# A change to a kernel

A Trainium2 kernel in raw Bass. Each change is traced through the code before it is run; then its result is given, and at the end why.

## The inputs

From the reference program:

~~~python
D_MODEL = 1024
BATCH = 1
SEQ = 512
DEPTH = 1
DEC_BATCH = 8
DEC_SEQ = 16
PAST_LEN = 256
CHUNK = 64
Q_BLOCK = 128
ROPE_THETA = 10000.0
EPS = 1e-6
RET_HEADS = 4
RET_DK = D_MODEL // RET_HEADS
RET_DV = 2 * RET_DK
RET_W_QK = RET_HEADS * RET_DK
RET_W_V = RET_HEADS * RET_DV
DIFF_HEADS = 8
DIFF_DH = D_MODEL // (2 * DIFF_HEADS)
DIFF_DV = 2 * DIFF_DH
DIFF_W_QK = DIFF_HEADS * 2 * DIFF_DH
DIFF_W_V = DIFF_HEADS * DIFF_DV
N_BRANCHES = 2
IN_COLS = 2 * RET_W_QK + 2 * RET_W_V + 2 * DIFF_W_QK + DIFF_W_V + N_BRANCHES * D_MODEL
N_GROUPS = 4
EXPERTS_PER_GROUP = 4
N_EXPERTS = N_GROUPS * EXPERTS_PER_GROUP
TOP_K = 2
D_EXPERT = 512
kernel_name = 'hybrid_retention_diffattn_hmoe_stream_step'
~~~

The reference program's inputs, by name, type and shape:

~~~text
x_prompt: float32 [1, 512, 1024]
x_sample: float32 [8, 16, 1024]
c_prompt: float32 [1, 1024]
c_sample: float32 [8, 1024]
cache_diff_k: float32 [1, 8, 256, 8, 128]
cache_diff_v: float32 [1, 8, 256, 8, 128]
state_ret: float32 [1, 8, 4, 256, 512]
w_ada: float32 [1, 1024, 6144]
b_ada: float32 [1, 6144]
norm1_g: float32 [1, 1024]
w_in: float32 [1, 1024, 11264]
diff_qnorm_g: float32 [1, 64]
diff_knorm_g: float32 [1, 64]
diff_lambda_q1: float32 [1, 64]
diff_lambda_k1: float32 [1, 64]
diff_lambda_q2: float32 [1, 64]
diff_lambda_k2: float32 [1, 64]
diff_subln_g: float32 [1, 128]
w_br_ret: float32 [1, 2048, 1024]
w_br_diff: float32 [1, 1024, 1024]
w_out: float32 [1, 1024, 1024]
norm2_g: float32 [1, 1024]
w_group: float32 [1, 1024, 4]
b_group: float32 [1, 4]
w_expert_router: float32 [1, 1024, 16]
b_expert: float32 [1, 16]
w1: float32 [1, 16, 1024, 512]
w3: float32 [1, 16, 1024, 512]
w2: float32 [1, 16, 512, 1024]
~~~

## The kernel

This version passes the check below. Parts that the changes do not touch are left out, as marked.

~~~python
import math
from contextlib import ExitStack
from typing import NamedTuple
import numpy as np
import concourse.bass as bass
from concourse import mybir
F32 = mybir.dt.float32
F32R = mybir.dt.float32r
I32 = mybir.dt.int32
BF16 = mybir.dt.bfloat16
ALU = mybir.AluOpType
ACT = mybir.ActivationFunctionType
AX = mybir.AxisListType.X
P = 128
D_MODEL = 1024
# ... lines 16 to 21 left out
NT = (SEQ + DEC_B * DEC_L) // P
NP_T = SEQ // P
KT = D_MODEL // P
# ... lines 25 to 33 left out
W = 512
# ... lines 35 to 49 left out
    def __init__(self, eng, sem, base=0):
        self.eng, self.sem, self.base, self.n = eng, sem, base, 0
# ... lines 52 to 56 left out
def mm3(pe, out, s_hi, s_lo, m_hi, m_lo, start, stop):
    pe.matmul(out, s_hi, m_hi, start=start, stop=False)
    pe.matmul(out, s_hi, m_lo, start=False, stop=False)
    return pe.matmul(out, s_lo, m_hi, start=False, stop=stop)
# ... lines 61 to 96 left out
        before = [0] * NT
# ... lines 98 to 105 left out
def retention_order():
# ... lines 107 to 112 left out
    for h in range(RH + 1):
# ... lines 114 to 116 left out
        if h:
# ... lines 118 to 120 left out
            pieces.append(f"BR{h - 1}")
            banks += [(f"BR{h - 1}a", five), (f"BR{h - 1}b", five)]
# ... lines 123 to 127 left out
        ad, sp = unit()
# ... lines 129 to 134 left out
    pieces += ["GR1", "DQ0", "DK0"]
    banks += [("GR1", five), ("DQ0", five)]
    return Order(pieces, banks, jobs)
ROPE_ORDER = (0, 4, 1, 2, 3)
def phase_r(nc, io, K):
# ... lines 140 to 146 left out
    with ExitStack() as ctx:
        sem = lambda name: K.semaphore("r_" + name)
        many = lambda name, n: [sem(f"{name}{i}") for i in range(n)]
        raw, lo, hi = K.ring
        S = nc.alloc_sbuf_tensor_at("r_S", [P, 8, RDV], F32, offset=K.wts_at + 32768)
        ada_raw = [nc.alloc_sbuf_tensor_at("a_raw0", [P, KT, W], F32, offset=K.wts_at + 32768)]
        sb = Map(nc, K.phase_base, K.sbuf_end)
        K.acc_ret = sb("acc_ret", [P, NT, D_MODEL], F32)
        K.after_acc_ret = sb.at
# ... lines 156 to 175 left out
        uraw = sb("r_ada_raw", [P, KT, UW], F32)
# ... lines 177 to 179 left out
        cS = sb("a_cS", [P, KT, 32], F32)
        sel = sb("a_sel", [P, 16], F32)
        gT = sb("a_gT", [P, KT], F32)
        scl = sb("a_scl", [P, KT, 9], F32)
        shf = sb("a_shf", [P, KT, 9], F32)
# ... lines 185 to 188 left out
        xT = sa("a_xT", [P, KT, NT * P], F32)
        sq = sa("a_sq", [P, D_MODEL], F32, at=at_xT)
        c10 = sa("a_c10", [10, D_MODEL], F32)
        mid = sa("a_mid", [P, KT, P], F32)
        modA = sa("a_mod", [P, 4 * W], F32)
        ada_raw += [sa(f"a_raw{i}", [P, KT, W], F32) for i in range(1, 4)]
        pj = K.pj
# ... lines 196 to 223 left out
        for name in weights:
            for p in range(4):
                if name[:2] == "BR" and p % 2:
                    uses[name, p] = (pj_done, o.done[name + "ab"[p // 2], NT - 1])
                elif name[:2] not in ("BR", "DK") and p == 3:
# ... lines 229 to 249 left out
        def unit_cols(u):
            return slice((4 * W) + u * UW, (4 * W) + (u + 1) * UW)
        def quarter(q):
            return (slice(None), slice(4 * (q // NT), 4 * (q // NT) + 4), slice(q % NT * P, (q % NT + 1) * P))
        @block.sync
        def _(sp):
            def load_ada(i):
                src = w_ada[:, BEGIN[i] * W:(BEGIN[i] + 1) * W].rearrange("(k p) n -> p k n", p=P)
                for half in range(2):
                    ks = slice(4 * half, 4 * half + 4)
                    sp.dma_start(ada_raw[i][:, ks], src[:, ks]).then_inc(a_in[i], 16)
            def load_piece(name, p):
                n, h = o.piece[name, p], int(name[-1])
                if n >= 4:
                    sp.wait_ge(*uses[weights[n // 4 - 1], p])
                if name[:2] == "QK":
                    for c, col in enumerate((COL_RQ, COL_RK)):
                        src = w_in[p * 256:(p + 1) * 256, col + h * RDK:col + (h + 1) * RDK].rearrange("(k r) n -> r k n", k=2)
                        sp.dma_start(raw[:, p, :, c * RDK:(c + 1) * RDK], src).then_inc(loaded[p], 16)
                elif name[:2] == "BR":
                    sp.dma_start(raw[:, p], halves_of(io["w_br_ret"][0], h * RDV)[p]).then_inc(loaded[p], 16)
                else:
                    c0 = {"V": COL_RV + h * RDV, "G": COL_RG + h * RDV, "GR": COL_GATE + h * W, "DQ": COL_DQ, "DK": COL_DK}[name[:-1]]
                    sp.dma_start(raw[:, p], rows_of(w_in, c0)[p]).then_inc(loaded[p], 16)
# ... lines 274 to 340 left out
            for p in range(2):
                load_piece("QK0", p)
            load_ada(2)
            load_ada(3)
            for p in (2, 3):
                load_piece("QK0", p)
# ... lines 347 to 350 left out
            for i, name in enumerate(weights[1:]):
# ... lines 352 to 354 left out
                for p in range(4 if name != "DK0" else 3):
                    load_piece(name, p)
# ... lines 357 to 385 left out
                    elif was[:2] == "BR":
# ... lines 387 to 411 left out
        def _(pool):
            def split_lo(name, p):
                pool.wait_ge(hi_done, o.piece[name, p] + 1)
                pool.tensor_tensor(lo[:, p], raw[:, p], hi[:, p].bitcast(F32), ALU.subtract).then_inc(lo_done, 1)
# ... lines 416 to 449 left out
        def _(act):
# ... lines 451 to 454 left out
            cT = pj[4][:, 0:10 * KT].rearrange("p (k c) -> p k c", c=10)
# ... lines 456 to 467 left out
            def take_xT(q):
                act.wait_ge(xT_done, q + 1)
                act.activation(xT[quarter(q)], pj[q % 4][:].rearrange("p (k c) -> p k c", c=P), ACT.Copy).then_inc(xT_a, 1)
# ... lines 471 to 475 left out
            def hi_h(k):
                act.wait_ge(h_done, k + 1)
                act.activation(K.hT_hi[:, k], xT[:, k], ACT.Copy).then_inc(h_hi, 1)
            def split_hi(name, p):
                act.wait_ge(loaded[p], loads[name, p])
                act.activation(hi[:, p], raw[:, p], ACT.Copy).then_inc(hi_done, 1)
            def take(name, dst, func, done=None):
                for t in range(NT):
                    bank_done(act, name, t)
                    act.activation(dst(t), pj[t][:], func).then_inc(pj_free[t], 1)
# ... lines 486 to 489 left out
            def squares(h, t):
                bank, base = (X, RH * 0) if t == NP_T else (pj[t], 0)
# ... lines 492 to 520 left out
            for k in range(4, KT):
# ... lines 522 to 524 left out
            for h in range(RH + 1):
                first = f"QK{h}" if h < RH else "GR0"
                if h:
                    b = f"BR{h - 1}"
# ... lines 529 to 540 left out
                if h < RH:
                    follow = f"BR{h - 1}" if h else "V0"
# ... lines 543 to 547 left out
                else:
                    take(first, lambda t: qk[:, t].rearrange("p a c -> p (a c)"), ACT.Sigmoid)
                    split_hi(f"BR{h - 1}", 3)
# ... lines 551 to 565 left out
                for t in range(NT):
# ... lines 567 to 569 left out
                    act.activation(v[:, t], pj[t][:], ACT.Copy).then_inc(pj_free[t], 1)
# ... lines 571 to 582 left out
            for p in range(3):
                split_hi("DQ0", p)
            take("GR1", lambda t: v[:, t], ACT.Sigmoid)
            split_hi("DQ0", 3)
# ... lines 587 to 589 left out
        def _(dve):
# ... lines 591 to 599 left out
            for q in range(1, 2 * NT, 2):
                dve.wait_ge(xT_done, q + 1)
                dve.tensor_copy(xT[quarter(q)], pj[q % 4][:].rearrange("p (k c) -> p k c", c=P)).then_inc(xT_d, 1)
            def modulate(half):
                ks = slice(4 * half, 4 * half + 4)
                mT = X[:, 0:KT * 9].rearrange("p (s k c) -> p s k c", s=2, c=9)
# ... lines 606 to 608 left out
                dve.scalar_tensor_tensor(scl[:, ks], mT[:, 1], 1.0, bc(gT[:, ks].unsqueeze(2), [P, 4, 9]), ALU.add, ALU.mult) \
                   .then_inc(scaled, 1)
                dve.tensor_copy(shf[:, ks], mT[:, 0]).then_inc(scaled, 1)
# ... lines 612 to 616 left out
                def lo_h(k):
                    dve.wait_ge(h_hi, k + 1)
                    dve.tensor_tensor(K.hT_lo[:, k], xT[:, k], K.hT_hi[:, k].bitcast(F32), ALU.subtract).then_inc(h_lo, 1)
# ... lines 620 to 657 left out
            def split_v4(h):
# ... lines 659 to 661 left out
                dve.tensor_copy(v4_hi[:], pj[NP_T][:]).then_inc(v4_split, 1)
                dve.wait_ge(v4_split, 2 * h + 1)
                dve.tensor_tensor(v4_lo[:], pj[NP_T][:], v4_hi[:].bitcast(F32), ALU.subtract).then_inc(v4_split, 1)
# ... lines 665 to 668 left out
            def gated_o(h, t):
                dve.wait_ge(sumsq, h * NT + t + 1)
                if t < NP_T:
                    bank_taken(dve, f"G{h}", t)
                    dve.tensor_tensor(gate[:, t], pj[t][:], gate[:, t], ALU.mult).then_inc(pj_free[t], 1)
                else:
                    dve.tensor_tensor(gate[:, t], X[:], gate[:, t], ALU.mult).then_inc(x_free, 1)
            def lo_oT(h, t):
                dve.wait_ge(oT_hi_done, h * NT + t + 1)
                s = (slice(None), slice(None), slice(t * P, (t + 1) * P))
# ... lines 679 to 690 left out
            def add_branch(h, j, t):
                bank_done(dve, f"BR{h}" + "ab"[j], t)
                a = K.acc_ret[:, t, j * W:(j + 1) * W]
                if h == 0:
                    ins = dve.tensor_scalar(a, pj[t][:], st[:, 3, t:t + 1], None, ALU.mult)
                else:
                    ins = dve.scalar_tensor_tensor(a, pj[t][:], st[:, 3, t:t + 1], a, ALU.mult, ALU.add)
# ... lines 698 to 754 left out
            for j, name in enumerate(("GR0", "GR1")):
                src = (qk[:].rearrange("p t a c -> p t (a c)"), v)[j]
                for t in range(NT):
                    bank_taken(dve, name, t)
                    bank_taken(dve, f"BR{RH - 1}" + "ab"[j], t)
# ... lines 760 to 762 left out
        def _(pe):
            pe.wait_ge(s_ident, 32)
            pe.wait_ge(silu_done, 1)
            for k in range(KT):
                last = pe.transpose(pj[4][:, 10 * k:10 * k + 10], c10[:, k * P:(k + 1) * P], K.ident[0:10, 0:10])
            last.then_inc(cT_done, 1)
            pe.wait_ge(cT_taken, 2)
            def stay_busy(n):
                for i in range(n):
                    pe.matmul(pj[4][:, 0:P], K.ident[:], K.ident[:], start=True, stop=True)
            stay_busy(36)
            def ada(i):
# ... lines 775 to 777 left out
                for k in range(KT):
                    j = k % NH
                    last = pe.matmul(sm[i % 2][32 * j:32 * j + 32], cS[:, k], ada_raw[i][:, k], start=(k < NH), stop=(k >= KT - NH))
                last.then_inc(mod_done, 1)
            def turn_mod(i):
                pe.wait_ge(mod_copied, i + 1)
                pe.wait_ge(s_sel, 16)
                pe.wait_ge(s_bias, 16)
                if i == 2:
                    pe.wait_ge(scaled, 2)
                for a in range(4):
                    m = BEGIN[i] * 4 + a
                    at = 36 * (i % 2) + 9 * a
                    last = pe.matmul(X[:, at:at + 9], modA[:, m * P:(m + 1) * P], sel[:, 0:9], start=True, stop=True)
                last.then_inc(modT_done, 1)
            def turn_x(q):
                t = q % NT
                if t >= 3:
                    pe.wait_ge(xT_d, t - 2)
                else:
                    pe.wait_ge(xn_done, t + 1)
                if q >= 4:
                    if q % 2:
                        pe.wait_ge(xT_d, (q - 4) // 2 + 1 + 2)
                    else:
                        pe.wait_ge(xT_a, (q - 4) // 2 + 1)
                for a in range(4):
                    k = 4 * (q // NT) + a
                    last = pe.transpose(pj[q % 4][:, a * P:(a + 1) * P], x[:, t, k * P:(k + 1) * P], K.ident[:])
                last.then_inc(xT_done, 1)
            def small(*job):
                n = o.job[job]
                if n >= 2:
# ... lines 811 to 817 stand in the diff
                        p, kk = i // 2, i % 2
                        between(i)
                        if kk == 0:
                            pe.wait_ge(lo_done, o.piece[name, p] + 1)
                        if name == "QK0":
                            pe.wait_ge(h_lo, k + 1)
                        for t in range(NT):
                            if k == 0:
                                turn = o.turn[name + part, t]
                                if turn:
                                    pe.wait_ge(pj_free[t], turn)
                                if part:
# ... lines 830 to 836 stand in the diff
                            last.then_inc(used, 1)
            def unit(u):
                out = small("AD", u)
                pe.wait_ge(u_in, 16 * (u + 1))
                for k in range(KT):
                    j = k % NH
                    last = pe.matmul(out[32 * j:32 * j + 32, 0:UW], cS[:, k], uraw[:, k], start=(k < NH), stop=(k >= KT - NH))
                last.then_inc(sm_done, 1)
            def spread(u):
                job_taken(pe, "AD", u)
                out = small("SP", u)
                pe.matmul(out[0:9, 0:UW], sel[:, 0:9], mod[:, u % 2], start=True, stop=True).then_inc(sm_done, 1)
            def turn_qk(h, t):
                pe.wait_ge(roped, h * NT + ROPE_ORDER.index(t) + 1)
                out = small("T", h, t)
                for a in range(4):
                    last = pe.transpose(out[:, a * P:(a + 1) * P], qk[:, t, a // 2, (a % 2) * P:(a % 2 + 1) * P], K.ident[:])
                last.then_inc(sm_done, 1)
            def scores(h, j):
                for t in range(j, NP_T) if j < NP_T else (NP_T,):
                    job_taken(pe, "T", h, t)
                out = small("C", h, j)
                ke = slice(j * P, (j + 1) * P)
                qs = slice(j * P, SEQ) if j < NP_T else ke
                w = qs.stop - qs.start
                for d in range(2):
                    last = pe.matmul(out[:, 0:w], qkT[:, 2 + d, ke], qkT[:, d, qs], start=(d == 0), stop=(d == 1))
                last.then_inc(sm_done, 1)
            def values(h, i):
# ... lines 866 to 868 left out
                for j in range(i + 1):
# ... lines 870 to 872 left out
                    last = pe.matmul(pj[i][:], scT[:, c:c + P], v[:, j], start=(j == 0), stop=(j == i))
# ... lines 874 to 985 left out
            hT = (K.hT_hi, K.hT_lo)
            u = 0
            for h in range(RH + 1):
                if h == 0:
                    project("QK0", *hT, in_start)
                else:
                    project(f"QK{h}" if h < RH else "GR0", *hT, lambda i: in_qk(h - 1, u, i))
                    project(f"BR{h - 1}", oT_hi, oT_lo, lambda i: in_branch(u + 1, i))
# ... lines 994 to 1005 left out
            project("DQ0", *hT, lambda i: None)
DIFF_GROUPS = ("K0", "V0", "Q1", "K1", "V1", "GD0", "GD1", "BR0", "BR1")
RING_GROUPS = DIFF_GROUPS + ("WO0",)
STEPS = KT * NT
# ... lines 1010 to 1014 left out
class Attention:
# ... lines 1016 to 1034 left out
    def stream(self, h, after, every=4, count=DEC_B):
# ... lines 1036 to 1045 left out
    def rows_squared(self, h, a):
        t = h - STEPS * RING_GROUPS.index(("K0", "V0", "K1", "V1")[2 * self.i + a]) - 2
# ... lines 1048 to 1090 left out
class Experts:
    def __init__(self, nc, io, K, ctx, banks):
        self.io, self.K = io, K
        sem = lambda name: K.semaphore("m_" + name)
# ... lines 1095 to 1104 left out
        self.lo = [piece(f"lo{i}", at[i], F32R) for i in range(RING)]
# ... lines 1106 to 1108 left out
        self.hi = [piece(f"hi{i}", hi_at[i], F32R) for i in range(RING)]
# ... lines 1110 to 1115 left out
        self.xT = [[sb(f"m_xT{i}_{n}", [P, KT, P], F32R) for n in ("hi", "lo")] for i in range(2)]
        sb = Map(nc, wt + 32768, wt + 36864)
        last_aT = tuple(sb(f"m_aT_last_{n}", [P, 4, P], F32R) for n in ("hi", "lo"))
# ... lines 1119 to 1271 left out
    def run_act(self, act):
        R = self.rounds(act)
        with act.Fori(0, R) as r:
            def high_part(n):
# ... lines 1276 to 1280 left out
                act.activation(self.hi[self.slot(n)][:], self.raw[self.slot(n)][:], ACT.Copy).then_inc(self.hi_done, 1)
# ... lines 1282 to 1341 left out
    def run_dve(self, dve, R, places_of, shares, late_weights):
        kind = lambda t: 0 if t < NP_T else 1
        with dve.Fori(0, R) as r:
# ... lines 1345 to 1360 left out
            def low_part(n):
                s = self.slot(n)
                dve.wait_ge(self.hi_done, r * (PIECES - 4) + n - 4 + 1)
                dve.tensor_tensor(self.lo[s][:], self.raw[s][:], self.hi[s][:].bitcast(F32), ALU.subtract).then_inc(self.lo_done, 1)
# ... lines 1365 to 1373 left out
            def take_x(e):
                for k in range(2):
                    s = slice(4 * k, 4 * k + 4)
# ... lines 1377 to 1379 left out
            def low_y(i, j):
                s = slice(j * W, (j + 1) * W)
# ... lines 1382 to 1442 left out
            def finish(t):
                g, x, gate = self.gx[0][t][:], self.K.x1[:, t], self.gt2[:, kind(t)]
                dve.wait_ge(self.spread, r * NT + t + 1)
                for j, bank in enumerate(self.spread_banks(t)):
                    s = slice(j * W, (j + 1) * W)
# ... lines 1448 to 1459 left out
    def run_pe(self, pe):
        K = self.K
        R = self.rounds(pe)
        with pe.Fori(0, R) as r:
# ... lines 1464 to 1490 left out
            def up(n, p, out, e):
                pe.wait_ge(*self.piece_low(r, n))
                hi, lo = (self.hi0[p], self.lo0[p]) if n < 4 else (self.hi[self.slot(n)], self.lo[self.slot(n)])
                for kk in range(2):
                    k = 2 * p + kk
                    last = mm3(pe, out[:], self.xT[e % 2][0][:, k], self.xT[e % 2][1][:, k], hi[:, kk], lo[:, kk], k == 0, k == KT - 1)
                last.then_inc(self.used, 1)
            def down(e, p):
# ... lines 1499 to 1504 left out
                hi, lo = self.hi[self.slot(n)], self.lo[self.slot(n)]
                for kk in range(2):
                    k = 2 * (p % 2) + kk
                    last = mm3(pe, self.Y[j][:], self.aT[e][0][:, k], self.aT[e][1][:, k], hi[:, kk], lo[:, kk], k == 0, k == 3)
# ... lines 1509 to 1548 left out
            def spread(i, t):
                pe.wait_ge(self.ot_done, r * 2 + i + 1)
                pe.wait_ge(self.y_lo_done, r * 4 + 2 * i + 2)
                for j, bank in enumerate(self.spread_banks(t)):
                    s = slice(j * W, (j + 1) * W)
# ... lines 1554 to 1569 left out
def phase_d(nc, io, K):
# ... lines 1571 to 1576 left out
    with ExitStack() as ctx:
        sem = lambda name: K.semaphore("d_" + name)
        many = lambda name, n: [sem(f"{name}{i}") for i in range(n)]
        raw, lo, hi = K.ring
# ... lines 1581 to 1593 left out
        oT1 = [sb(f"d_oT1_{n}", [P, HH, NT * P], F32R, at=at + j * HH * NT * P * 4) for j, n in enumerate(("hi", "lo"))]
# ... lines 1595 to 1599 left out
        oT0 = [sb(f"d_oT0_{n}", [P, HH, NT * P], F32R, at=at + j * HH * NT * P * 4) for j, n in enumerate(("hi", "lo"))]
# ... lines 1601 to 1626 left out
        mT = [[sb("g_mT_hi0", [P, KT, P], F32R), sb("g_mT_lo0", [P, KT, P], F32R)]]
        sb = Map(nc, K.wts_at + 32768, K.wts_at + 49152)
        mT.append([sb("g_mT_hi1", [P, KT, P], F32R), sb("g_mT_lo1", [P, KT, P], F32R)])
        h2T = [sb(f"g_h2T{i}", [P, KT, P], F32) for i in range(2)]
        K.h2 = sb("g_h2", [P, NT, D_MODEL], F32, at=base + 20480)
# ... lines 1632 to 1639 left out
        K.x1 = sb("g_x1", [P, NT, D_MODEL], F32)
        K.wgt = sb("g_wgt", [P, 2, NT], F32)
        K.rounds = sb("g_rounds", [P, 4], I32)
        wr = sb("g_wr", [P, KT, 20], F32)
# ... lines 1644 to 1648 left out
        s1 = sb("g_s1", [P, 8, NT], F32)
        A = sb("g_A", [P, 2, NT, NE], F32)
        Atot = sb("g_Atot", [P, NE], F32)
        Asum = sb("g_Asum", [P, NT, NE], F32)
        prod = sb("g_prod", [P, NT, NE], F32)
        gst = sb("g_st", [P, 6, 8], F32)
        K.after_small = sb.at
        sb = Map(nc, at + 16384, at + 20480)
        gains = sb("d_gains", [P, 2, DDH], F32)
        lv = sb("d_lv", [P, 4, DDH], F32)
        sb = Map(nc, at + 20480, at + 24576)
        mp_in = sb("d_mask_p_in", [P, P + CHUNK], F32)
        ms_in = sb("d_mask_s_in", [P, 3 * P], F32)
        pj = K.pj
        B = [ctx.enter_context(nc.psum_tensor(f"d_B{i}", [P, W], F32)) for i in range(3)]
        loaded, hi_done, lo_done, used = many("w_loaded", 4), sem("w_hi_done"), sem("w_lo_done"), sem("w_used")
        pj_done, pj_free = sem("pj_done"), many("pj_free", NT)
        done, free = sem("small_done"), many("small_free", 3)
        rope_in, lam_in, mask_in, mask_set = map(sem, ("rope_in", "lambda_in", "masks_in", "masks_set"))
        spilled, acc_in, kc_in, vc_in = sem("acc_ret_spilled"), sem("acc_ret_in"), sem("kc_in"), many("vc_in", 2)
        krow_out, vrow_out = sem("krow_out"), sem("vrow_out")
        squared, reduced, roped = map(sem, ("squared", "reduced", "roped"))
        nmax_done, A_done, osq, normed = map(sem, ("nmax_done", "A_done", "o_squared", "o_normed"))
        qB_zero, qB_done, ATs_zero, snmax_done, sA_done = map(
            sem, ("qB_zero", "qB_done", "ATs_zero", "snmax_done", "sA_done"))
        oT_hi_done, link, lam_exp, lam_sum, fin = map(sem, ("oT_hi_done", "dve_link", "lam_exp", "lam_sum", "acc_done"))
        o_loaded, o_hi_done, o_lo_done = many("out_w_loaded", 4), sem("out_w_hi_done"), sem("out_w_lo_done")
        x_in, gt1_in, mods_in, small_in = map(sem, ("x_in", "gt1_in", "mods_in", "small_in"))
        m_turned, m_hi, w_done, x1_done, x1_sq, x1_var, x1_std = map(
# ... lines 1678 to 1684 stand in the diff
        group = RING_GROUPS.index
        kind = lambda t: 0 if t < NP_T else 1
        half_of = lambda j: slice(j * W, (j + 1) * W)
        LAST = len(DIFF_GROUPS) + 1
        def out_bank(t, j):
            return 2 * (t % 2) + j
        def out_turn(t, j):
            return 2 * t + 2 - j
        def turned_bank(t, a):
            return pj[4] if t < NP_T - 1 or a == 0 else B[t - 3]
        def piece_source(name, p):
            i = int(name[-1])
            if name[:2] == "WO":
                return rows_of(io["w_out"][0], i * W)[p]
            if name[:2] == "BR":
                return rows_of(io["w_br_diff"][0], i * W)[p]
            col = {"Q": COL_DQ, "K": COL_DK, "V": COL_DV, "GD": COL_GATE + D_MODEL}[name[:-1]]
            return rows_of(w_in, col + i * W)[p]
        def piece_number(name, p):
            return 4 * group(name) + p - 3
        def piece_used(eng, name, p):
            if p < 3:
                eng.wait_ge(used, 3 * group(name) + p + 1)
            else:
                bank_done(eng, name, NT - 1)
        def bank_done(eng, name, t):
            eng.wait_ge(pj_done, group(name) * NT + t + 1)
        def bank_taken(eng, name, t):
            eng.wait_ge(pj_free[t], (group(name) if name != "Q0" else -1) + 2)
# ... lines 1714 to 1721 left out
        def norm_index(i, a):
            return 2 * i + a
        def exp_of(u, m):
            return E[:, u % 2] if m == 0 else E[:, 2] if u % 2 == 0 else vc[:, 1, 0]
        def unit_of(u):
            return u // HH, u % HH, (u // HH + 1) * P
        @block.sync
        def _(sp):
            def load_piece(name, p):
                if group(name):
                    piece_used(sp, DIFF_GROUPS[group(name) - 1], p)
                sp.dma_start(raw[:, p], piece_source(name, p)).then_inc(loaded[p], 16)
            def cached(ap, i, b):
                return ap[0, b].rearrange("l h d -> l (h d)")[:, i * W:(i + 1) * W].rearrange("(k p) c -> p k c", p=P)
            def load_kc(i, b):
                if b:
                    job_done(sp, "K", i, b - 1, 1)
                elif i:
                    job_done(sp, "K", 0, DEC_B - 1, 1)
                sp.dma_start(kc[:], cached(io["cache_diff_k"], i, b)).then_inc(kc_in, 16)
            def load_vc(i, j):
                if j:
                    job_done(sp, "V", i, j - 1)
                for e in range(2):
                    sp.dma_start(vc[:, e], cached(io["cache_diff_v"], i, 2 * j + e)).then_inc(vc_in[e], 16)
            def send_rows(name, i, src, out):
                flat = lambda ap: ap.rearrange("l h d -> l (h d)")[:, i * W:(i + 1) * W]
                sp.dma_start(flat(io[f"o_{name}_p"][0, 0]).rearrange("(t p) c -> p t c", p=P), src[:, 0:NP_T]).then_inc(out, 16)
                sp.dma_start(flat(io[f"o_{name}_s"][0].rearrange("b l h d -> (b l) h d")), src[:, NP_T]).then_inc(out, 16)
            def load_out(p):
                sp.dma_start(o_raw[:, p], piece_source("WO1", p)).then_inc(o_loaded[p], 16)
            load_piece("K0", 3)
            sp.dma_start(rope[:], io["rope_diff"]).then_inc(rope_in, 16)
            sp.dma_start(gains[:, 0], io["diff_qnorm_g"].broadcast_to([P, DDH])).then_inc(rope_in, 16)
            sp.dma_start(gains[:, 1], io["diff_knorm_g"].broadcast_to([P, DDH])).then_inc(rope_in, 16)
            for j, name in enumerate(("q1", "k1", "q2", "k2")):
                sp.dma_start(lv[:, j], io["diff_lambda_" + name].broadcast_to([P, DDH])).then_inc(lam_in, 16)
            sp.dma_start(lam[:, 5:6], io["csign"]).then_inc(lam_in, 16)
            sp.dma_start(gsub[:], io["diff_subln_g"].broadcast_to([P, DDV])).then_inc(lam_in, 16)
            sp.dma_start(mp_in[:], io["mask_p"]).then_inc(mask_in, 16)
            sp.dma_start(ms_in[:], io["mask_s"]).then_inc(mask_in, 16)
            sp.dma_start(io["acc_ret_d"], acc[:]).then_inc(spilled, 16)
            load_kc(0, 0)
            for s in range(STEPS * len(DIFF_GROUPS)):
                name, m = place(s)
                for half in halves:
                    i = half.i
                    b = half.keys_turned(s)
                    if some(b) and (b + 1 < DEC_B or i == 0):
                        load_kc(*((i, b + 1) if b + 1 < DEC_B else (1, 0)))
                    j = half.s_valued(s)
                    if some(j) and j + 1 < DEC_B // 2:
                        load_vc(i, j + 1)
                    if half.combined(s) == U - 1:
                        sp.wait_ge(A_done, (i + 1) * U)
                        load_vc(i, 0)
                    if half.rows_turned(s, 1) == NT - 1:
                        sp.wait_ge(roped, (norm_index(i, 1) + 1) * NT)
                        send_rows("k", i, rows[1], krow_out)
                    if name == ("Q1", "GD0")[i] and m == 4:
                        for t in range(NT):
                            bank_taken(sp, f"V{i}", t)
                        send_rows("v", i, v[i], vrow_out)
                if s % 10 == 9 and (name != "BR1" or s % STEPS < 20):
                    load_piece(RING_GROUPS[group(name) + 1], s % STEPS // 10)
                if name == "BR0" and m == 5:
                    job_done(sp, "O", 0, NT - 1)
                    job_done(sp, "V", 1, DEC_B // 2 - 1)
                    sp.wait_ge(vrow_out, 64)
                    sp.dma_start(acc[:, :, 0:W], io["acc_ret_d"][:, :, 0:W]).then_inc(acc_in, 16)
                if name == "BR0" and m == 10:
                    sp.dma_start(acc[:, :, W:], io["acc_ret_d"][:, :, W:]).then_inc(acc_in, 16)
# ... lines 1794 to 1812 left out
            for p in (2, 3):
                load_piece("WO0", p)
# ... lines 1815 to 1832 left out
        def _(pool):
            def block_q(i):
# ... lines 1835 to 1837 left out
                for m in range(2):
                    r = slice(m * DDH, (m + 1) * DDH)
# ... lines 1840 to 1847 left out
            pool.tensor_copy(mp[:], mp_in[:]).then_inc(mask_set, 1)
            pool.tensor_copy(ms[:], ms_in[:]).then_inc(mask_set, 1)
            def low_part_out(p):
                n = piece_number("WO0", p)
                pool.wait_ge(lo_done, n)
                pool.wait_ge(hi_done, n + 1)
                pool.tensor_tensor(lo[:, p], raw[:, p], hi[:, p].bitcast(F32), ALU.subtract).then_inc(lo_done, 1)
            for i in range(2):
                block_q(i)
            for q in range(4):
                pool.wait_ge(o_hi_done, q + 1)
                pool.tensor_tensor(o_lo[:, q], o_raw[:, q], o_hi[:, q].bitcast(F32), ALU.subtract).then_inc(o_lo_done, 1)
                if q > 0:
                    low_part_out(q - 1)
            low_part_out(3)
            for p in range(4):
                pool.wait_ge(moe.hi0_done, p + 1)
                pool.tensor_tensor(moe.lo0[p][:], moe.raw0[p][:], moe.hi0[p][:].bitcast(F32), ALU.subtract).then_inc(moe.lo0_done, 1)
            pool.wait_ge(w_done, 2 * NT)
            for i in range(2):
                pool.memset(moe.xe[i][:], 0.0).then_inc(moe.xe_zero, 1)
            pool.memset(moe.w_slot[:], 0.0).then_inc(moe.w_zero, 1)
            moe.run_pool(pool)
        @block.scalar
        def _(act):
            def split_hi(name, p):
                act.wait_ge(loaded[p], 16 * (group(name) + (p == 3)))
                act.activation(hi[:, p], raw[:, p], ACT.Copy).then_inc(hi_done, 1)
# ... lines 1876 to 1882 stand in the diff
                job = norm_index(i, a) * NT + t
                bank_taken(act, "QK"[a] + str(i), t)
                if job >= 2:
                    act.wait_ge(reduced, job - 1)
                if t < 2 and job >= NT:
                    act.wait_ge(roped, job - t)
                act.activation(tmp[:, t % 2], rows[a][:, t], ACT.Square).then_inc(squared, 1)
            def take(name, t, dst):
                bank_done(act, name, t)
                act.activation(dst[:, t], pj[t][:], ACT.Copy).then_inc(pj_free[t], 1)
            def take_tile(name, t):
                if name == "K0":
                    take_rows(0, 1, t)
                elif name == "V0":
                    take("V0", t, v0)
                elif name == "Q1":
                    take_rows(1, 0, t)
                elif name == "K1":
                    take_rows(1, 1, t)
                elif name == "V1":
                    if t == 0:
                        act.wait_ge(spilled, 16)
                    take("V1", t, v1)
                elif name == "GD0":
                    take("GD0", t, sg[:, :, 0:W])
                elif name == "GD1":
                    take("GD1", t, sg[:, :, W:])
            def take_T(i, a, t):
# ... lines 1911 to 1941 left out
                    act.activation(kcT[:, :, k * P:(k + 1) * P], job_bank("K", i, b, k)[:].rearrange("p (h c) -> p h c", c=P),
                                   ACT.Copy).then_inc(job_free("K", i, b, k), 1)
            def s_exp(i, b):
                act.wait_ge(snmax_done, i * DEC_B + b + 1)
                if b:
                    job_done(act, "B", i, b - 1)
                else:
                    job_done(act, "P", i, U - 1)
                act.activation(Ps[:], job_bank("C", i, b)[:, 0:KEYS], ACT.Exp, bias=sms[:, 1:2],
                               accum_out=sms[:, 2:3]).then_inc(job_free("C", i, b), 1)
            def take_O(i, t):
                job_done(act, "O", i, t)
                if i == 0 and t == 0:
                    act.wait_ge(krow_out, 64)
                src = job_bank("O", i, t)[:]
                if t < NP_T:
                    act.activation(oT[i][0][:, :, t * P:(t + 1) * P], src.rearrange("p (h c) -> p h c", c=P), ACT.Copy).then_inc(oT_hi_done, 1)
                else:
                    act.activation(oT[i][0][:, :, SEQ:].rearrange("p h (j c) -> p h j c", c=32),
                                   src.rearrange("p (j h c) -> p h j c", h=HH, c=32), ACT.Copy).then_inc(oT_hi_done, 1)
            for t in range(NT):
                take_rows(0, 0, t)
            for s in range(STEPS * len(DIFF_GROUPS)):
                name, m = place(s)
                t = (s + NT - 1) % STEPS
                if s >= STEPS - NT + 1 and t < NT:
                    take_tile(DIFF_GROUPS[(s + NT - 1) // STEPS - 1], t)
                if name == "BR0" and 6 <= m < 6 + NT:
                    bank_taken(act, "GD0", m - 6)
                    bank_taken(act, "GD1", m - 6)
                    act.activation(sg[:, m - 6], sg[:, m - 6], ACT.Sigmoid).then_inc(gate_done, 1)
                if m == 2:
                    split_hi(name, 3)
                if s == 13:
                    act.wait_ge(lam_sum, 1)
                    act.activation(lam[:, 2:4], lam[:, 0:2], ACT.Exp).then_inc(lam_exp, 1)
                elif m in (7, 12, 17) and (name != "BR1" or m < 17):
                    split_hi(RING_GROUPS[group(name) + 1], (m - 7) // 5)
                if (name, m) in (("BR0", 17), ("BR1", 4), ("BR1", 9), ("BR1", 14)):
                    p = 0 if name == "BR0" else m // 5 + 1
                    act.wait_ge(o_loaded[p], 16)
                    act.activation(o_hi[:, p], o_raw[:, p], ACT.Copy).then_inc(o_hi_done, 1)
                for half in halves:
                    i = half.i
                    for a in range(2):
                        if some(half.rows_squared(s, a)):
                            square_rows(i, a, half.rows_squared(s, a))
                        if some(half.rows_turned(s, a)):
                            take_T(i, a, half.rows_turned(s, a))
                    if some(half.turned(s)):
                        take_A(i, half.turned(s))
                    if some(half.scored(s)):
                        for a in (1, 0):
                            exps(i, half.scored(s), a)
                    if some(half.valued(s - 3)):
                        n = half.valued(s - 3)
                        square_o(i, n, o[i][:, n // HH, n % HH * P:(n % HH + 1) * P])
                    if some(half.s_valued(s - 2)):
                        j = half.s_valued(s - 2)
                        square_o(i, U + j, o[i][:, NP_T, j * P:(j + 1) * P])
                    if some(half.keys_turned(s)):
                        take_keys(i, half.keys_turned(s))
                    if some(half.out_turned(s)):
# ... lines 2005 to 2055 left out
        def _(dve):
# ... lines 2057 to 2060 left out
            def constants_ready():
                dve.wait_ge(rope_in, 3 * 16)
                do(dve.tensor_scalar(gains[:, 0], gains[:, 0], SCALE, None, ALU.mult))
                for a in range(2):
                    for m in range(2):
                        for e in range(2):
                            h32 = slice(e * 32, (e + 1) * 32)
# ... lines 2068 to 2112 left out
                dve.tensor_reduce(sm[:, u % 4, 2 + m:3 + m], job_bank("S", i, u, m)[:, 0:unit_of(u)[2]], AX, ALU.max, negate=True) \
# ... lines 2114 to 2129 left out
                dve.tensor_scalar(o[i][:, t, h * P:(h + 1) * P], job_bank("P", i, u)[:, 0:P], sm[:, u % 4, 6:7], None, ALU.mult) \
# ... lines 2131 to 2164 left out
            def lo_O(i, t):
                dve.wait_ge(oT_hi_done, i * NT + t + 1)
                src, his, los = job_bank("O", i, t)[:], oT[i][0], oT[i][1]
                if t < NP_T:
                    s = (slice(None), slice(None), slice(t * P, (t + 1) * P))
# ... lines 2170 to 2174 left out
            def low_part(name, p):
                n = piece_number(name, p)
                dve.wait_ge(hi_done, n + 1)
                dve.tensor_tensor(lo[:, p], raw[:, p], hi[:, p].bitcast(F32), ALU.subtract).then_inc(lo_done, 1)
            constants_ready()
            for s in range(STEPS * len(DIFF_GROUPS)):
                name, m = place(s)
                norm = {"K0": (0, 0), "V0": (0, 1), "K1": (1, 0), "V1": (1, 1)}.get(name)
                turns = (9, 13, 14, 16, 18) if name == "K1" else (7, 9, 11, 13, 15)
                for half in halves:
# ... lines 2185 to 2193 left out
                        s_take_o(i, half.s_valued(s))
                    if some(half.s_scored(s - 3)):
                        s_scale(i, half.s_scored(s - 3))
                    if some(half.out_turned(s)):
                        lo_O(i, half.out_turned(s))
                    if some(half.s_turned(s)):
                        s_fold(i, half.s_turned(s))
                    b = half.s_scored(s)
                    if some(b):
                        s_maxima(i, b)
                        if i and b == 2:
                            o_variance(i, slice(0, U))
                        elif i and 3 <= b < 3 + NP_T:
                            o_norm(i, b - 3)
                    if half.s_valued(s - (4 if i else 8)) == DEC_B // 2 - 1:
                        o_variance(i, slice(U if i else 0, U + 4))
                        if i:
                            o_norm(i, NP_T)
                    if i == 0 and s in O_NORM:
                        o_norm(0, O_NORM.index(s))
                if norm:
                    if 1 <= m <= NT:
                        head_squares(*norm, m - 1)
                    if m == (NT + 2 if name == "K1" else NT + 1):
                        head_root(*norm)
                    elif m == 2 and name == "K0":
                        lambda_sums()
                    elif m == 16 and name == "K0":
                        lambdas()
                    elif m in turns:
                        rotate(*norm, turns.index(m))
                if m == 3:
                    low_part(name, 3)
                elif m in (8, 13, 18) and name != "BR1":
                    low_part(RING_GROUPS[group(name) + 1], (m - 8) // 5)
                if name == "BR1" and m == 0:
                    for t in range(NT):
                        bank_done(dve, "BR0", t)
                        dve.wait_ge(gate_done, t + 1)
                        dve.tensor_tensor(sg[:, t, 0:W], pj[t][:], sg[:, t, 0:W], ALU.mult).then_inc(pj_free[t], 1)
                    dve.wait_ge(acc_in, 16)
                    for t in range(NT):
                        bank_taken(dve, "BR0", t)
                        dve.tensor_tensor(acc[:, t, 0:W], acc[:, t, 0:W], sg[:, t, 0:W], ALU.add).then_inc(fin, 1)
            def merge(t):
                bank_done(dve, "BR1", t)
                dve.wait_ge(gate_done, t + 1)
                dve.tensor_tensor(sg[:, t, W:], pj[t][:], sg[:, t, W:], ALU.mult).then_inc(pj_free[t], 1)
                bank_taken(dve, "BR1", t)
                dve.tensor_tensor(acc[:, t, W:], acc[:, t, W:], sg[:, t, W:], ALU.add).then_inc(fin, 1)
            def lo_merged(t):
                for a in range(2):
                    k = slice(4 * a, 4 * a + 4)
                    dve.wait_ge(m_hi, 2 * t + a + 1)
                    dve.tensor_tensor(mT[t % 2][1][:, k], B[a][:].rearrange("p (k c) -> p k c", c=P), mT[t % 2][0][:, k].bitcast(F32),
                                      ALU.subtract).then_inc(free[a], 1)
            def add_out(t, j):
                b, n = out_bank(t, j), out_turn(t, j)
                dve.wait_ge(w_done, n)
                if n > 1:
                    dve.wait_ge(x1_done, n - 1)
                dve.tensor_tensor(gated[:, j], pj[b][:], gt1[:, kind(t), half_of(j)], ALU.mult).then_inc(pj_free[b], 1)
                dve.wait_ge(pj_free[b], LAST + t // 2 + 1)
                x = K.x1[:, t, half_of(j)]
                dve.tensor_tensor(x, x, gated[:, j], ALU.add).then_inc(x1_done, 1)
            def norm_x(t):
                c = slice(t, t + 1)
# ... lines 2261 to 2318 left out
            dve.wait_ge(total_done, 1)
# ... lines 2320 to 2347 left out
        def _(pe):
# ... lines 2349 to 2359 left out
            def scores(i, u):
# ... lines 2361 to 2366 left out
                part = [slice(m * DDH, (m + 1) * DDH) for m in range(2)]
# ... lines 2368 to 2394 left out
            def s_scores(i, b):
# ... lines 2396 to 2400 left out
                strips = [slice(32 * h, 32 * h + 32) for h in range(HH)]
# ... lines 2402 to 2437 left out
                    if some(half.valued(s)):
                        values(i, half.valued(s))
                    if some(half.s_valued(s)):
                        s_values(i, half.s_valued(s))
                    for a in range(2):
                        if some(half.rows_turned(s, a)):
                            turn_rows(i, a, half.rows_turned(s, a))
                    if some(half.out_turned(s)):
                        turn_out(i, half.out_turned(s))
                    if some(half.turned(s)):
                        turn(i, half.turned(s))
                    if some(half.s_turned(s)):
                        s_turn(i, half.s_turned(s))
                    if some(half.keys_turned(s)):
                        turn_keys(i, half.keys_turned(s))
                    if some(half.s_scored(s)):
                        s_scores(i, half.s_scored(s))
            def step(name, k, t):
                g, p, kk = group(name), k // 2, k % 2
                if k == 0:
                    pe.wait_ge(pj_free[t], g + 1)
                s = slice(t * P, (t + 1) * P)
                stands = (K.hT_hi, K.hT_lo)
                q = k
                if name[:2] == "BR":
                    stands, q = oT[k // HH], k % HH
                    if k % HH == 0:
                        job_taken(pe, "O", k // HH, t)
                last = mm3(pe, pj[t][:], stands[0][:, q, s], stands[1][:, q, s], hi[:, p, kk], lo[:, p, kk], k == 0, k == KT - 1)
# ... lines 2467 to 2472 stand in the diff
                    for t in range(NT):
                        attend(g * STEPS + k * NT + t)
                        if kk == 0 and t == 0 and piece_number(name, p) >= 0:
                            pe.wait_ge(lo_done, piece_number(name, p) + 1)
                        last = step(name, k, t)
                    if kk and k < KT - 1:
                        last.then_inc(used, 1)
            def turn_merged(t):
                pe.wait_ge(fin, NT + t + 1)
                for a in range(2):
                    pe.wait_ge(free[a], jobs.count[a] + t)
                    for c in range(4):
                        last = pe.transpose(B[a][:, c * P:(c + 1) * P], acc[:, t, (4 * a + c) * P:(4 * a + c + 1) * P], K.ident[:])
                    last.then_inc(m_turned, 1)
            def out_columns(t, j):
                b = out_bank(t, j)
                pe.wait_ge(pj_free[b], LAST + t // 2)
                for k in range(KT):
                    p, kk = k // 2, k % 2
                    if k % 4 == 0:
                        pe.wait_ge(free[k // 4], jobs.count[k // 4] + t + 1)
                    if kk == 0 and t == 0:
                        pe.wait_ge(*((o_lo_done, p + 1) if j else (lo_done, piece_number("WO0", p) + 1)))
                    w = (o_hi, o_lo) if j else (hi, lo)
                    last = mm3(pe, pj[b][:], mT[t % 2][0][:, k], mT[t % 2][1][:, k], w[0][:, p, kk], w[1][:, p, kk], k == 0, k == KT - 1)
                last.then_inc(w_done, 1)
            def turn_h2(t, a):
                q = 2 * t + a
# ... lines 2501 to 2511 left out
            def stay_busy(n):
                for i in range(n):
                    pe.matmul(pj[3][:, 0:P], K.ident[:], K.ident[:], start=True, stop=True)
            def logits(t):
# ... lines 2516 to 2519 left out
                for k in range(KT):
                    last = pe.matmul(B[2][:, t * 20:(t + 1) * 20], h2T[t % 2][:, k], wr[:, k], start=(k == 0), stop=(k == KT - 1))
# ... lines 2522 to 2529 left out
            for t in range(NT):
                for k in range(HH, KT):
# ... lines 2532 to 2534 left out
                    if t == NT - 1 and k == KT - 3:
# ... lines 2536 to 2561 left out
            pe.matmul(B[0][:, 0:NE], tri[:, P:2 * P], Atot[:], start=True, stop=True).then_inc(total_done, 1)
# ... lines 2563 to 2623 left out
    K = type("K", (), {})()
    K.sbuf_end = nc.sbuf_usable_end if not callable(nc.sbuf_usable_end) else nc.sbuf_usable_end()
# ... lines 2626 to 2628 left out
def program(nc, io, stop=None):
    with ExitStack() as ctx:
        K, sb = setup(nc)
# ... lines 2632 to 2634 left out
        K.semaphore = semaphore
        K.ident = sb("ident", [P, P], F32)
        K.g16 = sb("g16", [P, RH], F32)
        K.pj = [ctx.enter_context(nc.psum_tensor(f"pj{i}", [P, W], F32)) for i in range(NT)]
        K.wts_at = sb.at
        K.ring = (nc.alloc_sbuf_tensor_at("ring_raw", [P, 4, 2, W], F32, offset=K.wts_at),
                  nc.alloc_sbuf_tensor_at("ring_lo", [P, 4, 2, W], F32R, offset=K.wts_at),
                  nc.alloc_sbuf_tensor_at("ring_hi", [P, 4, 2, W], F32R, offset=K.wts_at + 16384))
        sb.at = K.hT_at = K.wts_at + 49152
        K.hT_hi = sb("hT_hi", [P, KT, NT * P], F32R)
        K.hT_lo = sb("hT_lo", [P, KT, NT * P], F32R)
        K.phase_base = sb.at
# ... lines 2647 to 2676 left out
~~~

## The check

Each version is built for the chip and then run in the instruction-level simulator with its race detector on. The run must end, and the outputs must be finite and agree with the reference within bounds. A version can fail by a data race, a semaphore race, a deadlock, NaN or inf, wrong values, a read of memory that it has not written, or a refusal by the build. The simulator fills memory that was never written with NaN and refuses most reads of bytes that still belong to an earlier tile.

## Change 1, to the kernel above

~~~diff
--- before.py
+++ after.py
@@ -811,7 +811,7 @@
                     pe.wait_ge(sm_free[n % 2], n // 2)
                 return sm[n % 2]
             def project(name, stat_hi, stat_lo, between):
-                parts = [("", range(KT))] if name[:2] != "BR" else [("a", range(4)), ("b", range(4))]
+                parts = [("", range(KT - (name == "DQ0")))] if name[:2] != "BR" else [("a", range(4)), ("b", range(4))]
                 for part, ks in parts:
                     for k in ks:
                         i = k + (4 if part == "b" else 0)
@@ -830,7 +830,7 @@
                                     job_taken(pe, "O", int(name[-1]), t)
                             s = slice(t * P, (t + 1) * P)
                             last = mm3(pe, pj[t][:], stat_hi[:, k, s], stat_lo[:, k, s], hi[:, p, kk], lo[:, p, kk],
-                                       k == 0, k == ks[-1])
+                                       k == 0, k == ks[-1] and name != "DQ0")
                             if k == ks[-1]:
                                 last.then_inc(pj_done, 1)
                         if kk and k != ks[-1]:
@@ -1678,7 +1678,7 @@
             sem, ("merged_turned", "merged_hi", "out_done", "x1_done", "x1_squared", "x1_var", "x1_std"))
         h2_done, h_turned, h_taken, logits_done = map(sem, ("h2_done", "h2_turned", "h2_taken", "logits_done"))
         shifted, exp_done, assigned, pos_done = map(sem, ("shifted", "exp_done", "assigned", "pos_done"))
-        counted, total_done, gate_done = sem("counted"), sem("total_done"), sem("gate_done")
+        counted, total_done, gate_done, q0_done = sem("counted"), sem("total_done"), sem("gate_done"), sem("q0_done")
         moe = Experts(nc, io, K, ctx, pj + B)
         block = ctx.enter_context(nc.Block())
         w_in = io["w_in"][0]
@@ -1876,7 +1876,9 @@
             def take_rows(i, a, t):
                 if i and a and t == 0:
                     act.wait_ge(krow_out, 32)
-                if (i, a) != (0, 0):
+                if (i, a) == (0, 0):
+                    act.wait_ge(q0_done, t + 1)
+                else:
                     bank_done(act, "QK"[a] + str(i), t)
                 act.activation(rows[a][:, t], pj[t][:], ACT.Copy).then_inc(pj_free[t], 1)
             def square_rows(i, a, t):
@@ -2467,6 +2469,9 @@
                 if k == KT - 1:
                     last.then_inc(pj_done, 1)
                 return last
+            for t in range(NT):
+                s = slice(t * P, (t + 1) * P)
+                mm3(pe, pj[t][:], K.hT_hi[:, KT - 1, s], K.hT_lo[:, KT - 1, s], hi[:, 3, 1], lo[:, 3, 1], False, True).then_inc(q0_done, 1)
             for g, name in enumerate(DIFF_GROUPS[:-1]):
                 for k in range(KT):
                     p, kk = k // 2, k % 2
~~~

### Trace

1. Hunks in order.
 - `parts`: for `"DQ0"` the k range becomes range(7); other names keep their ranges. Touches pj[0..4], ring `hi`/`lo`, `used`, `pj_done` of the retention phase.
 - `stop` of `mm3`: never true for `"DQ0"`.
 - New semaphore `q0_done` in the diff-attention phase.
 - `take_rows`: (0, 0) now waits `q0_done >= t + 1`; other cases keep `bank_done`.
 - PE of `phase_d`: five new `mm3` calls before the group loop, reading `K.hT_hi[:, 7, s]`, `K.hT_lo[:, 7, s]`, `hi[:, 3, 1]`, `lo[:, 3, 1]`, adding into pj[t] with start False, stop True, and incrementing `q0_done`.

2. Counts of `project("DQ0", ...)`. Before: k = 0..7, with `last.then_inc(used, 1)` under `if kk and k != ks[-1]`, so at k = 1, 3, 5: three increments. Now ks[-1] = 6: k = 1, 3, 5 still differ from 6 and have kk = 1; k = 6 has kk = 0. Three again. `pj_done` rises at k = 6 for t = 0..4, five times as before. The wait on `lo_done` for p = 3 sits at kk == 0, k = 6, and still runs. `between(i)` is `lambda i: None` here, so the missing eighth trip drops nothing. No count moves.

3. What does the earlier `pj_done` release? It now says "k = 0..6 done" rather than "piece 3 finished". In the retention phase, `uses[name, p]` for p == 3 uses it to allow a reload of piece 3. The load loop ends with `for p in range(4 if name != "DK0" else 3)`, so after DQ0 only pieces 0, 1, 2 are reloaded in that phase. Piece 3 of DQ0 stays in the ring to the end of the phase. The printed lines show no consumer of DQ0's banks in that phase: `take_rows(0, 0, t)` of the next phase reads them.

4. Is the accumulation sound across the phases? pj[t] comes from `K.pj`, allocated once in `program`, so the bank is the same. k = 0 used start True; by the Trainium skill's PSUM page the bits then stay set until another first-matmul write covers that bank and quadrant, so a matmul without the flag adds. After DQ0 the printed PE code issues nothing else into pj[0..4], and the new `mm3` calls come first among the printed PE lines of the group loop. All three of their matmuls carry start False. The sum over k = 0..7 would be complete if the operands are intact.

5. Does `q0_done` work? PE increments once per t, in order, to 5. ACT waits 1, 2, 3, 4, 5 in `for t in range(NT): take_rows(0, 0, t)`. Each then does `pj_free[t]` += 1, and `step("K0", 0, t)` waits `pj_free[t] >= 1`. PE's new matmuls wait on nothing from ACT, so there is no cycle. One incrementing engine, so no mixed increments. The increment is attached to the third matmul returned by `mm3`; matmuls complete in program order. This piece closes.

6. Are `hi[:, 3, 1]` and `lo[:, 3, 1]` still DQ0's bytes when PE reads them in `phase_d`? First the writers of `hi[:, 3]`. ACT's `split_hi("K0", 3)` runs at m == 2, after the five `take_rows(0, 0, t)`, which wait `q0_done` up to 5. So that write follows all five reads of `hi`. DVE's `low_part("K0", 3)` waits `hi_done >= piece_number + 1` = 4 * 0 + 3 - 3 + 1 = 1, which is that ACT write, so DVE's write of `lo[:, 3]` also follows the reads.

7. Third writer: the ring tensors. `ring_raw` is at `offset=K.wts_at` and `ring_lo` is also at `offset=K.wts_at`; only `ring_hi` is at +16384. Shape [P, 4, 2, W] at 4 bytes gives 4096 bytes per piece. Hence `raw[:, 3]` is bytes 12288..16383 from wts_at, and `lo[:, 3, 1]` is bytes 14336..16383: inside it. Every write of `raw[:, 3]` destroys `lo[:, 3]`.

8. Who writes `raw[:, 3]` first in `phase_d`? The sync engine: its first printed DMA is `load_piece("K0", 3)`. In `load_piece`, `if group(name):` guards `piece_used`; `group("K0")` = RING_GROUPS.index("K0") = 0, so the wait is skipped. The queue goes directly to `sp.dma_start(raw[:, p], piece_source(name, p)).then_inc(loaded[p], 16)`. There is no wait on `q0_done`, `pj_done` or any other semaphore before it.

9. Could something unseen order it? A boundary between the two phases' blocks orders the DMA after DQ0's matmuls of the previous phase, which is what the unguarded load relied on. The new matmuls are on the PE side of the same block in which the sync engine issues the DMA, so a boundary before the block cannot come between them. PE's preamble lines in `phase_d` (2349 on) are left out, but a PE wait on `loaded[3]` would only make the read certainly follow the overwrite, and a sync wait before `load_piece("K0", 3)` is not printed: `load_piece` and the preceding `def`s follow directly from `def _(sp):`. The engines run independently and meet only through semaphores, as the Trainium skill's overview says.

10. Loop by hand. t = 0: PE issues three matmuls, the second reading `lo[:, 3, 1]`. t = 2 and t = 4 read the same 2048 bytes per partition. Meanwhile the DMA writes 128 partitions × 4096 bytes = 512 KiB over the same place. The DMA's latency may let the early trips read the old bytes, but no semaphore joins the two, so the read and the write are concurrent on every schedule. If the DMA won, Q0 would take raw K0 weights as its low part and the values would also be wrong; that is secondary.

11. Remaining operands. `K.hT_hi` and `K.hT_lo` are persistent buffers at `K.hT_at`, still used by `step` in this phase, so k = 7 is intact. Operand dtypes equal those of the other `mm3` calls: F32R ring and hT. No new SBUF or PSUM space. One semaphore more; the total is in left-out lines, while 256 exist.

12. Weighing. Counts, accumulation bits and the `q0_done` handshake hold. The unordered pair is the PE read of `lo[:, 3, 1]` against the sync queue's unguarded DMA into `raw[:, 3]`, which shares its bytes. It is present on every schedule and ranks above possible wrong values for Q0. The forecast is a data race in SBUF at the start of the diff-attention phase.

Verdict before the run: it fails with a data race (chance of passing: 4 in 100).

### Result

The version failed with a data race.

~~~text
RaceCondition: Single-core race (core 0)
READ(ring_lo_52) without proper synchronization with prior op WRITE(ring_raw_51) that updates d_w_loaded3 to 16, but this READ only waited on d_w_loaded3 >= 0 since its last clear or decrement (16 increments before that are not counted). The prior op is SDMA packets on HWDGE queue of SP (qSPDynamicHW) engines 0,1,2,3,4,5,6,7,8,9,10,11,12,13,14,15 (#384 on engine 0).
Prior Instruction I-6138 :  SP DMACopy out=[dt.float32@ring_raw_51_set+3072:[[4096, 128], [512, 2], [1, 512]]] in=[dt.float32@w_in_set+8657920:[[11264, 128], [1441792, 2], [1, 512]]] queue=qSPDynamicHW mode=Copy oob_is_err=True cce_op=AluOpType.bypass single_packet=False ant_dge_precooked=True  update:S[d_w_loaded3]+=16
Current Instruction I-12574 :  PE Matmult out=[dt.float32@pj0_set:[[512, 128], [1, 512]]] in=[dt.float32r@ring_lo_52_set+3584:[[4096, 128], [1, 512]], dt.float32r@hT_hi_54_set+4480:[[5120, 128], [1, 128]]] start_tensor_calc=False stop_tensor_calc=False tile_size=(128, 128) tile_position=(0, 0) 
~~~

## Trying a fix

Steps 7 and 8 found this fault. WRITE(ring_raw_51) at +3072 is the load of `raw[:, 3]` that raises d_w_loaded3. READ(ring_lo_52) at +3584 is `lo[:, 3, 1]` in the new `mm3` into pj0. The repair must hold that load until `q0_done` reaches NT.

~~~diff
--- before.py
+++ after.py
@@ -1751,4 +1751,5 @@
             def load_out(p):
                 sp.dma_start(o_raw[:, p], piece_source("WO1", p)).then_inc(o_loaded[p], 16)
+            sp.wait_ge(q0_done, NT)
             load_piece("K0", 3)
             sp.dma_start(rope[:], io["rope_diff"]).then_inc(rope_in, 16)
~~~

The fifth `q0_done` increment sits on the last PE matmul that reads piece 3 of DQ0, so the load now follows all five trips. ACT and DVE overwrite `hi` and `lo` later still. No count or space moves. The new risk is a cycle: the left-out PE lines before the loop would have to wait on a DMA that the sync queue issues after the new wait. They are likely definitions, so a pass is expected. Chance of passing: 90 in 100.

The patched version passed the check.

The run confirms that the wait orders the load of `raw[:, 3]` after the five new reads, and that the guessed-at left-out PE lines close no cycle; the patched version was not run on a chip. The patch cures the fault and keeps the whole change. It gives up the overlap of the new matmuls with all sync loads. By the printed lines the wait and the load could also stand after the constant loads; where those loads write is set in left-out lines.

## Why change 1 failed

A read and a write of the same bytes on two queues need a semaphore order between them; the code and the message decide this. Before the change the unguarded load was safe because the printed reads of DQ0's piece 3 all stood in `phase_r`; the boundary itself is left out. The Trainium skill's overview says that engines meet only through semaphores, so a chip can be harmed: an early DMA gives Q0 wrong low-part weights (not run).

The trace in hindsight. The forecast was right, and steps 7 and 8 decided it. Step 9 rested partly on left-out lines, the PE preamble of `phase_d` and the boundary between phases; the message settles that PE had not waited on that load. The pass of the patched version, which keeps the bank sums and the `q0_done` handshake, supports steps 4 and 5 in the simulator. Step 10's remark on wrong values was never reached by the run. That second effect would follow from the same race, and the patched version does not have it.

To carry over. When a read of a ring buffer is moved into a later phase, check by byte offset every buffer that shares its memory, and look for any write there that no wait orders after the moved read, such as a load whose wait is skipped because the old reads had already ended.
